# A change to a kernel

A Trainium2 kernel in raw Bass. Each change is traced through the code before it is run; then its result is given, and at the end why.

## The inputs

From the reference program:

~~~python
D_MODEL = 1024
BATCH = 1
SEQ = 1024
DEPTH = 1
DEC_BATCH = 8
DEC_SEQ = 4
PAST_LEN = 512
PAGE_SIZE = 128
N_BRANCH = 4
BRANCH_W = D_MODEL // 4
H_A = 4
HD_A = BRANCH_W // H_A
Q_BLOCK = 128
SB_BIAS_INIT = -8.0
H_B = 4
DK_B = BRANCH_W // H_B
DV_B = BRANCH_W // H_B
CHUNK_B = 64
W_C = BRANCH_W
H_C = 4
CONV_C = 4
RG_C = 8.0
W_D = BRANCH_W
POOL_WINDOWS = (2, 4, 8, 16)
POOL_G = len(POOL_WINDOWS)
POOL_HIST = max(POOL_WINDOWS) - 1
D_FF = 2816
CONV_F = 3
D_PLE = 256
EPS = 1e-6
IN_SIZES = (BRANCH_W,) * 10 + (N_BRANCH * D_MODEL,)
F32 = jnp.float32
kernel_name = 'hybrid_sb_hgrn2_rglru_pool_decoder_step'
~~~

The reference program's inputs, by name, type and shape:

~~~text
x_prompt: float32 [1, 1024, 1024]
x_sample: float32 [8, 4, 1024]
cache_k: float32 [1, 40, 128, 4, 64]
cache_v: float32 [1, 40, 128, 4, 64]
state_hgrn: float32 [1, 8, 4, 64, 64]
state_rglru_h: float32 [1, 8, 256]
state_rglru_conv: float32 [1, 8, 3, 256]
state_pool: float32 [1, 8, 15, 256]
state_ffn_conv: float32 [1, 8, 2, 5632]
page_table: int32 [8, 4]
p_prompt: float32 [1, 1, 1024, 256]
p_sample: float32 [1, 8, 4, 256]
norm_mix: float32 [1, 1024]
w_in: float32 [1, 1024, 6656]
q_norm: float32 [1, 64]
k_norm: float32 [1, 64]
sb_bias: float32 [1, 4]
lb_logits: float32 [1, 256]
hgrn_norm: float32 [1, 64]
conv_c_w: float32 [1, 4, 256]
conv_c_b: float32 [1, 256]
w_rg_a: float32 [1, 4, 64, 64]
b_rg_a: float32 [1, 256]
w_rg_x: float32 [1, 4, 64, 64]
b_rg_x: float32 [1, 256]
lam: float32 [1, 256]
w_pool: float32 [1, 4, 64, 64]
pool_scale: float32 [1, 256]
w_branch: float32 [1, 4, 256, 1024]
w_out: float32 [1, 1024, 1024]
norm_ffn: float32 [1, 1024]
w_up: float32 [1, 1024, 5632]
conv_f_w: float32 [1, 3, 5632]
conv_f_b: float32 [1, 5632]
w_down: float32 [1, 2816, 1024]
norm_ple: float32 [1, 1024]
w_ple_gate: float32 [1, 1024, 1024]
w_ple: float32 [1, 256, 1024]
~~~

## The kernel

This version passes the check below. Parts that the changes do not touch are left out, as marked.

~~~python
from contextlib import ExitStack
import numpy as np
import concourse.bass as bass
from concourse import mybir
F32 = mybir.dt.float32
F32R = mybir.dt.float32r
I32 = mybir.dt.int32
ALU = mybir.AluOpType
ACT = mybir.ActivationFunctionType
ds = bass.ds
P = 128
D = 1024
SEQ = 1024
DB, DL = 8, 4
NS = DB * DL
T = SEQ + NS
KD = D // P
# ... lines 18 to 23 left out
NF = FF // P
DPLE = 256
KP = DPLE // P
# ... lines 27 to 29 left out
SPAN = T // 3
SPANS = tuple((g * SPAN, SPAN) for g in range(3))
# ... lines 32 to 60 left out
UP = KD // 2
PLE = UP + NF
FIRST_D, FIRST_N = 5, 16
DOWN_BANKS = (0, 1, 2, 6, 7, 3, 4, 5)
# ... lines 65 to 82 left out
FILL_STEPS = {s: j for j, s in enumerate((0, 2, 6, 8, 12, 14, 16, 18, 20, 22, 24, 28, 30))}
# ... lines 84 to 93 left out
def parts(place):
    first = 0
    for name, n in PLACES:
        if name == place:
            return range(first, first + n)
        first += n
# ... lines 100 to 108 left out
class Link:
# ... lines 110 to 112 left out
        for ins in inss:
# ... lines 114 to 116 left out
    def rounds(self, times, body):
        first = self.n
        body(0)
        per = self.n - first
        with self.eng.Fori(1, times) as i:
            self.base, self.n = i * per, first
            body(i)
            assert self.n == first + per
        self.base, self.n = 0, first + times * per
def rounds(eng, times, body):
    body(0)
    with eng.Fori(1, times) as i:
        body(i)
def wait_prior(eng, sem, value):
    if not isinstance(value, int) or value > 0:
        eng.wait_ge(sem, value)
def program(nc, a, o):
    with ExitStack() as ctx:
# ... lines 135 to 137 left out
        def S(name):
            if name not in sems:
                sems[name] = ctx.enter_context(nc.semaphore(name))
            return sems[name]
# ... lines 142 to 154 left out
        Z = BIG[:, 0:16 * T].rearrange("p (c t) -> p c t", c=16)
# ... lines 156 to 186 left out
        xs = Region().take(KD, T)
# ... lines 188 to 256 left out
        X, raw = Z[:, 0:KD, :], Z[:, KD:2 * KD, :]
# ... lines 258 to 279 left out
        Gh, Gl = rounded("Gh", R0, 2, T), rounded("Gl", R0 + 2 * T, 2, T)
        Dh, Dl = rounded("Dh", R0 + 4 * T, 2, KD, P), rounded("Dl", R0 + 4 * T + 2 * KD * P, 2, KD, P)
# ... lines 282 to 284 left out
        dSS, sigp, yout = Y[:, 1], V, Y
        fhist = small[:, 0:32]
        def psb(b):
            return ps[b // 3][:, (b % 3) * 512:(b % 3) * 512 + SPAN] if b < 6 else pst[b - 6][:, 0:SPAN]
# ... lines 289 to 301 left out
        def _(sp):
            sp.dma_start(zw[:, 0], a["wz"][0]).then_inc(S("zk_in0"), 16)
            sp.dma_start(par[:], a["par"]).then_inc(S("params_in"), 16)
            for k in range(KD):
                sp.dma_start(xs[:, k, :], a["x"][k]).then_inc(S(f"x_in{X_SEMS[k]}"), 16)
# ... lines 307 to 324 left out
            outs = 0
            def out(name, src, idx=None):
                nonlocal outs
                dst = o[name] if idx is None else o[name][idx]
                sp.dma_start(dst, src).then_inc(S("stored"), 16)
                outs += 16
# ... lines 331 to 338 left out
            for i in range(2):
                sp.dma_start(o["pool_s"][i][:, :, HIST - DL:], Z[:, XD + i, SEQ:T].rearrange("p (b t) -> p b t", b=DB))\
                    .then_inc(S("stored"), 16)
                sp.dma_start(o["pool_s"][i][:, :, 0:HIST - DL], a["phist"][i][:, :, DL:]).then_inc(S("stored"), 16)
                outs += 32
            out("pool_p", Z[:, XD:XD + 2, SEQ - HIST:SEQ])
            sp.wait_ge(S("stored"), outs)
# ... lines 346 to 354 left out
            for i in range(2):
# ... lines 356 to 368 left out
                sp.wait_ge(S("stored"), outs)
# ... lines 370 to 376 left out
            def page_in(n):
                src, dst = ("ck", kp) if n < DB else ("cv", vp)
                bb = PV_ORDER[n % DB]
                for g in range(PAGES):
                    page = sp.value_load(pt[0:1, bb * PAGES + g:bb * PAGES + g + 1], min_val=0, max_val=39)
                    sp.dma_start(dst[n % 4][:, g], a[src][ds(page, 1)].rearrange(
# ... lines 383 to 390 left out
            def early_gate(i, u):
                src = gates[i * EARLY + TURN_OF[u] + QKS] if isinstance(i, int) else \
                    gates[ds(i * EARLY + (TURN_OF[u] + QKS), 1)].rearrange("o p t -> (o p) t")
                sp.dma_start(SIG[:, SIG_OF[u]], src).then_inc(S(f"early_in{u}"), 16)
            def late_weights(i, v):
                src = a["wgl"][i, v] if isinstance(i, int) else a["wgl"][ds(i, 1), v].rearrange("o p k m -> (o p) k m")
                sp.dma_start(uraw[:, v % 2], src).then_inc(S(f"uw_in{v % 2}"), 16)
            def branch_weights(i, q):
                src = a["wb"][q] if isinstance(i, int) else \
                    a["wb"][ds(i * 2 + q, 1)].rearrange("o p n k m -> (o p) n k m")
# ... lines 401 to 408 left out
            sp.wait_ge(S("stored"), outs)
# ... lines 410 to 426 left out
            with sp.Fori(1, 4) as i:
                sp.wait_ge(S("m_added"), i * 8 - 4)
                sp.dma_start(mixes[ds(i * 2, 1)].rearrange("o p t -> (o p) t"), SIG[:, SIG_OF[3]])\
# ... lines 430 to 440 left out
                sp.dma_start(mixes[ds(i * 2 + 1, 1)].rearrange("o p t -> (o p) t"), SIG[:, SIG_OF[7]])\
# ... lines 442 to 453 left out
            def tiles(r, src):
                for half in range(2):
                    if isinstance(r, int) and r == 0:
# ... lines 457 to 460 left out
            def outer(name, i, half):
                x = a[name]
                return x[i * 2 + half] if isinstance(i, int) else x[ds(i * 2 + half, 1)].rearrange("o p k m -> (o p) k m")
            def up_weights(c):
                tiles(c + UP, lambda half: a["wu"][c, :, half] if isinstance(c, int) else
                      a["wu"][ds(c, 1), :, half].rearrange("o p k m -> (o p) k m"))
# ... lines 467 to 469 left out
            for q in range(2):
                sp.dma_start(X[:, q, :], a["x"][q]).then_inc(S(f"x_in{q}"), 16)
            with sp.Fori(1, 4) as i:
                tiles(i, lambda half: outer("wo", i, half))
                for q in range(2):
                    sp.wait_ge(S(f"x_in{q}"), i * 16 + 16)
                    sp.dma_start(X[:, ds(i * 2 + q, 1), :], a["x"][ds(i * 2 + q, 1)].rearrange("o p t -> p o t"))\
                        .then_inc(S(f"x_in{q}"), 16)
            up_weights(0)
            up_weights(1)
            sp.wait_ge(S("n2_h"), 8)
            sp.dma_start(draw, a["wd"][0]).then_inc(S("d_in"), 16)
            with sp.Fori(1, 11) as i:
                up_weights(i * 2)
                sp.wait_ge(S("d_lo"), i)
                sp.dma_start(draw, a["wd"][ds(i, 1)].rearrange("o p k d m -> (o p) k d m")).then_inc(S("d_in"), 16)
                up_weights(i * 2 + 1)
            def gate_weights(i):
                tiles(i + PLE, lambda half: outer("wpg", i, half))
            gate_weights(0)
            sp.wait_ge(S("d_lo"), NF // 2 + 2)
            sp.dma_start(draw, a["wpl"]).then_inc(S("d_in"), 16)
            sp.wait_ge(S("g_ready"), NF - 1)
            sp.dma_start(V, a["pe"]).then_inc(S("pe_in"), 16)
            sp.wait_ge(S("d_added"), 11 * PIECES)
# ... lines 495 to 503 stand in the diff
                ins = None
                for k in range(kk):
                    for g, (t0, n) in enumerate(SPANS):
                        ins = nc.tensor.matmul(psb(3 * out + g), w[:, k], rhs[:, k, t0:t0 + n],
                                               start=first and k == 0, stop=last and k == kk - 1)
                return ins
            def whole(out, w, rhs, first=True, last=True):
                for g, (t0, n) in enumerate(SPANS):
                    ins = nc.tensor.matmul(psb(3 * out + g), w, rhs[:, t0:t0 + n], start=first, stop=last)
                return ins
            def fill(p, halves=(0, 1)):
                u, part = divmod(p, 3)
                if 0 in halves:
                    if part == 0:
                        pe.wait_ge(S("w_lo"), ZB + u + 1)
                    if fill_before(p):
                        pe.wait_ge(S("gate_out"), fill_before(p))
                for k in range(4 * halves[0], 4 * halves[-1] + 4):
                    for w, x in ((Uh, Hh), (Uh, Hl), (Ul, Hh)):
                        ins = nc.tensor.matmul(psb(fill_bank(p)), w[:, u % 2, k], x[:, k, part * PART:part * PART + PART],
                                               start=(k == 0 and w is Uh and x is Hh), stop=(k == KD - 1 and w is Ul))
                if 1 in halves:
                    ins.then_inc(S("gate_done"), 1)
            def dense3(out, w, x, kk, ready=None, between=None):
                for k in range(kk):
                    if ready == "mixed":
                        if k == MIX_POOL:
                            pe.wait_ge(S("mix_lo4"), 1)
                        else:
                            pe.wait_ge(S("mix_lo"), k + int(k < MIX_POOL))
                    elif ready is not None:
                        pe.wait_ge(S(ready[0]), ready[1] + k + 1)
                    for wp, xp in ((0, 0), (0, 1), (1, 0)):
                        for g, (t0, n) in enumerate(SPANS):
                            ins = nc.tensor.matmul(psb(3 * out + g), w[wp][:, k], x[xp][k][:, t0:t0 + n],
                                                   start=(k == 0 and wp == xp), stop=(k == kk - 1 and wp == 1))
                    if between is not None and k == between[0]:
                        between[1]()
                return ins
            def chunks(x):
                return [x[:, k] for k in range(x.shape[1])]
            normed_x = ([nh(k) for k in range(KD)], chunks(Fl))
            for k in range(KD):
                if k == KD - 2:
                    pe.wait_ge(S(f"x_in{X_SEMS[-1]}"), X_COUNTS[-1])
                    pe.wait_ge(S("n1_ss"), 8)
                    for g, (t0, n) in enumerate(SPANS):
                        if g == 2:
                            pe.wait_ge(S("n1_ln"), 1)
                        nc.tensor.matmul(pst[g % 2][:, 0:n], cc("mean"), SS[:, t0:t0 + n], start=True, stop=True)\
# ... lines 554 to 565 left out
            def block_z(user):
                r = RING.index(user)
                pe.wait_ge(S("w_lo"), r + 1)
                dense3(slot_of(user), (Uh[:, r % 2], Ul[:, r % 2]), (chunks(Hh), chunks(Hl)), KD)\
# ... lines 570 to 583 left out
            for k in range(KD):
                pe.wait_ge(S("h_lo"), k + 1)
                for s in range(2):
# ... lines 587 to 589 left out
                    for w, x in ((Uh, Hh), (Uh, Hl), (Ul, Hh)):
                        for g, (t0, n) in enumerate(SPANS):
                            ins = nc.tensor.matmul(psb(3 * s + g), w[:, s, k], x[:, k, t0:t0 + n],
                                                   start=(k == 0 and w is Uh and x is Hh),
                                                   stop=(k == KD - 1 and w is Ul))
# ... lines 595 to 745 left out
            def transposes(s):
# ... lines 747 to 749 left out
                for g in range(TURNS[s], TURNS[s + 1]):
# ... lines 751 to 755 left out
                    if n is None and j0:
                        ins = nc.tensor.transpose(pst[g % 2][0:NS, 0:P], beta[:, PAST:PAST + NS], cc("ident"))
                    else:
                        for j in range(j0, min(j0 + 4, PAGES if n is None else n // 4 + 1)):
# ... lines 760 to 825 left out
            for s in range(ITEMS + 2):
                n = head_of(s - 2) if 2 <= s else None
                if n is not None and n % 2:
# ... lines 829 to 839 left out
                if ahead is not None and ahead % 2 == 0 and ahead // 2 >= SHORT:
# ... lines 841 to 847 left out
            def gate_piece(ks):
                for k in ks:
                    for w, x in ((Uh, Hh), (Uh, Hl), (Ul, Hh)):
                        for g, (t0, n) in enumerate(SPANS):
                            ins = nc.tensor.matmul(psb(3 + g), w[:, 0, k], x[:, k, t0:t0 + n],
                                                   start=(k == 0 and w is Uh and x is Hh),
                                                   stop=(k == KD - 1 and w is Ul))
# ... lines 855 to 865 left out
            def m_round(i):
                for u in range(8):
# ... lines 868 to 873 left out
                    if v >= 0 and (i or v):
# ... lines 875 to 879 left out
                        dense3(gate_slot(i), (Uh[:, v % 2], Ul[:, v % 2]), (chunks(Hh), chunks(Hl)), KD)\
# ... lines 881 to 888 left out
                    dense3(m_slot(i, u), (mwh[:, q, n], mwl[:, q, n]),
                           (chunks(Bh[:, 2 * n:2 * n + 2]), chunks(Bl[:, at:at + 2])), 2)\
# ... lines 891 to 898 left out
            for c in range(KD):
# ... lines 900 to 903 left out
                dense3(q, (Uh[:, q], Ul[:, q]), (chunks(Hh), chunks(Ml)), KD, "mixed" if c == 0 else None)\
                    .then_inc(S(f"u_done{q}"), 1)
            pe.wait_ge(S("r_added"), KD - 1)
            pe.wait_ge(S("r_ss"), KD - 1)
            whole(0, cc("mean"), nSS, last=False).then_inc(S("norm_sum"), 1)
            def last_square():
                pe.wait_ge(S("r_sq"), KD)
                whole(0, cc("mean"), nSQ7, first=False).then_inc(S("norm_sum"), 1)
            def half_piece(n, kk):
                d, (t0, m) = n // 3, SPANS[n % 3]
                for w, x in ((Dh, Gh), (Dh, Gl), (Dl, Gh)):
                    ins = nc.tensor.matmul(psb(DOWN_BANKS[n % 8]), w[:, kk, d], x[:, kk, t0:t0 + m],
                                           start=(kk == 0 and w is Dh and x is Gh), stop=(kk == 1 and w is Dl))
# ... lines 917 to 931 left out
            def up(i, q, half):
                first = isinstance(i, int) and i == 0
                pe.wait_ge(S("w_lo"), i * 4 + (ULO + 2 * UP + 2 * q + half + 1))
                if first and q == 0:
# ... lines 936 to 941 left out
                elif first:
                    pe.wait_ge(S(f"u_free{1 - half}"), 1)
                else:
                    done = PIECES if not isinstance(i, int) else FIRST_N
                    last = max(n for n in range(done) if DOWN_BANKS[n % 8] // 3 == half)
                    pe.wait_ge(S("d_added"), i * PIECES + (last + 1 - PIECES))
                    if isinstance(i, int):
                        pe.wait_ge(S(f"u_free{half}"), i * 2 + 1)
                first_block = first and q == half == 0
                dense3(1 - half if first and q == 0 else half, (Uh[:, half], Ul[:, half]), normed_x, KD,
                       ("n2_h", 0) if first_block else None, (5, last_square) if first_block else None)\
                    .then_inc(S(f"u_done{half}"), 1)
            def u_round(i):
                for q in range(2):
                    for half in range(2):
                        up(i, q, half)
                    if q == 0 and not isinstance(i, int):
                        down(i - 1, range(PIECES))
            rounds(pe, 10, u_round)
# ... lines 961 to 970 left out
                    pe.wait_ge(S("u_free1"), 22)
                ins = half_piece(n, 0)
            ins.then_inc(S("g_free"), 1)
            for n in range(FIRST_N, PIECES):
                half_piece(n, 1)
            pe.wait_ge(S("d_lo"), 12)
            for n in range(8):
                pe.wait_ge(S("d_added"), 10 * PIECES + (n - 7))
                half_piece(n, 0)
            pe.wait_ge(S("g_ready"), NF - 1)
            for n in range(8):
                half_piece(n, 1)
            for n in range(8, PIECES):
                if n == 3 * FIRST_D:
                    pe.wait_ge(S("d_lo"), 13)
                pe.wait_ge(S("d_added"), 10 * PIECES + (n - 7))
                half_piece(n, 0)
                half_piece(n, 1)
            def final_sums():
                pe.wait_ge(S("d_added"), 11 * PIECES)
                pe.wait_ge(S("r_ss"), 2 * KD - 2)
                pe.wait_ge(S("r_sq"), 2 * KD)
                for g, (t0, n) in enumerate(SPANS):
                    if g == 2:
                        pe.wait_ge(S("n1_ln"), 5)
# ... lines 996 to 1010 stand in the diff
                        pe.wait_ge(S("p_gfree"), i * 2 + q)
                    first_block = first and q == 0
                    if first_block:
# ... lines 1014 to 1020 stand in the diff
            link = Link(act, S("act_chain"))
            def rstd(src, dst):
                link(nc.scalar.activation(spans(dst), src, ACT.Ln, bias=epsc))
                return nc.scalar.activation(dst, dst, ACT.Exp, scale=-0.5)
            epsc = small[:, 90:91]
            act.wait_ge(S("lam_steps"), 1)
            for k in range(KD):
                act.wait_ge(S(f"x_in{X_SEMS[k]}"), X_COUNTS[k])
                if k >= 2:
                    act.wait_ge(S("n1_ss"), k - 1)
                nc.scalar.activation(SQ[:, k % 2], xs[:, k, :], ACT.Square).then_inc(S("n1_sq"), 1)
            act.preload_act_table_set("natural_log_exp_and_others")
            for g, (t0, n) in enumerate(SPANS):
                act.wait_ge(S("norm_sum"), g + 1)
                nc.scalar.activation(RS[:, t0:t0 + n], pst[g % 2][:, 0:n], ACT.Ln, bias=epsc).then_inc(S("n1_ln"), 1)
            act.wait_ge(S("n1_ln"), 3)
            nc.scalar.activation(RS, RS, ACT.Exp, scale=-0.5).then_inc(S("norm_rs"), 1)
            act.wait_ge(S("lam_steps"), 2)
            nc.scalar.activation(small[:, 4:6], small[:, 2:4], ACT.Exp, scale=-1.0).then_inc(S("c_exp"), 1)
            for k in range(KD):
                if k == 2:
                    for i in range(2):
                        act.wait_ge(S("zc_done"), KD + i)
                        nc.scalar.activation(spans(XC[:, i]), slab(i), ACT.Copy).then_inc(S(f"z_free{i}"), 1)
                act.wait_ge(S("h_n"), k + 1)
                nc.scalar.activation(Hh[:, k], xs[:, k, :], ACT.Copy).then_inc(S("h_hi"), 1)
# ... lines 1047 to 1052 left out
            def rates(i):
                if i:
                    act.wait_ge(S("c_scanned"), i)
                for g, (dst, bias) in enumerate(((cR, "b_rg_a"), (cI, "b_rg_x"))):
# ... lines 1057 to 1070 left out
            def turned_v(n):
                for g in range(3):
                    m = 3 * n + g
                    act.wait_ge(S("vt_done"), m + 1)
                    j, t0, nt, w = (n + 2) % 4, 4 * g, (4, 4, 1)[g], (P, P, NS)[g]
                    nc.scalar.activation(VT[0:w, t0:t0 + nt, j * P:j * P + P],
# ... lines 1077 to 1107 left out
            def gate_out(p):
# ... lines 1109 to 1111 left out
                nc.scalar.activation(gstage[:, p % 2], psb(fill_bank(p)), ACT.Copy).then_inc(S("gate_out"), 1)
# ... lines 1113 to 1146 left out
            for i in range(2):
# ... lines 1148 to 1162 left out
                for l, m in enumerate(LEVELS):
# ... lines 1164 to 1208 left out
            def sticks(s):
# ... lines 1210 to 1212 left out
                if n is None:
# ... lines 1214 to 1226 left out
            def turned(s):
                n = head_of(s)
                for g in range(TURNS[s], TURNS[s + 1]):
                    j0 = 4 * (g - TURNS[s])
                    act.wait_ge(S("a_tdone"), g + 1)
                    if n is None:
# ... lines 1233 to 1273 left out
            def m_round(i, last=False):
                first = isinstance(i, int) and i == 0
                for u in range(8):
                    if first and u < 4:
# ... lines 1278 to 1290 left out
                    if u == 5 and not last:
                        branch_high(i + 1, 0)
                if not last:
# ... lines 1294 to 1310 left out
            def spread(c, scale, done):
                link(nc.scalar.activation(raw[:, c], X[:, c], ACT.Copy, scale=pc(scale, c)))
# ... lines 1313 to 1315 left out
            for c in range(KD):
                q = c % 2
                act.wait_ge(S(f"u_done{q}"), c // 2 + 1)
# ... lines 1319 to 1324 left out
                nc.scalar.activation(nSQ if c < KD - 1 else nSQ7, X[:, c], ACT.Square).then_inc(S("r_sq"), 1)
# ... lines 1326 to 1332 left out
            def u_round(i, last=False):
                def at(x, q):
                    c = i * 2 + q
                    return x[:, c:c + 1] if isinstance(i, int) else x[:, ds(c, 1)]
                for q in range(2):
                    for half in range(2):
                        act.wait_ge(S(f"u_free{half}"), i * 2 + (q + 1))
                        if half == 0:
                            if q or not isinstance(i, int) or i:
                                act.wait_ge(S("split_raw" if last and q else "g_ready"), i * 2 + q)
# ... lines 1343 to 1356 left out
                        if not (last and q):
                            tile_high(i * 2 + (UP + q + 1), half)
                        if q == 1 and half == 0:
                            act.wait_ge(S("d_in"), i * 16 + 16)
                            if last:
                                act.wait_ge(S("d_done"), 9 * PIECES + FIRST_N)
                                nc.scalar.activation(Dh[:, :, 0:FIRST_D], draw[:, :, 0:FIRST_D], ACT.Copy)\
                                    .then_inc(S("d_hi"), 1)
                            else:
                                wait_prior(act, S("d_done"), i * PIECES)
                                nc.scalar.activation(Dh, draw, ACT.Copy).then_inc(S("d_hi"), 1)
                    act.wait_ge(S("u_tapped"), i * 2 + (q + 1))
                    nc.scalar.activation(V[:, 0], V[:, 0], ACT.Gelu_apprx_tanh).then_inc(S("u_gelu"), 1)
                    for half in (range(2) if last and q else range(0) if last else (q,)):
                        act.wait_ge(S("split_raw"), i * 2 + (half + 1))
                        if last and half:
                            act.wait_ge(S("d_done"), 10 * PIECES)
                        elif last:
                            act.wait_ge(S("g_free"), 1)
                        nc.scalar.activation(Gh[:, half], dSQ if last and not half else V[:, 0], ACT.Copy)\
                            .then_inc(S("split_hi"), 1)
            link.rounds(10, u_round)
            u_round(10, True)
            act.preload_act_table_set("natural_log_exp_and_others")
            for q in range(2):
                tile_high(PLE, q)
            act.wait_ge(S("d_done"), 10 * PIECES)
            nc.scalar.activation(Dh[:, :, FIRST_D:KD], draw[:, :, FIRST_D:KD], ACT.Copy).then_inc(S("d_hi"), 1)
            for d in range(KD):
# ... lines 1386 to 1389 left out
                nc.scalar.activation(dSQ, X[:, d, :], ACT.Square).then_inc(S("r_sq"), 1)
            act.wait_ge(S("d_in"), 16 * (NF // 2 + 1))
            act.wait_ge(S("d_done"), 11 * PIECES)
            for q in range(2):
                nc.scalar.activation(Dh[:, :, q:q + 1], draw[:, :, q:q + 1], ACT.Copy).then_inc(S("d_hi"), 1)
            act.wait_ge(S("pe_in"), 16)
            nc.scalar.activation(Gh, V, ACT.Copy).then_inc(S("mix_hi"), 1)
            for g, (t0, n) in enumerate(SPANS):
                act.wait_ge(S("norm_sum"), 6 + g)
                nc.scalar.activation(nRS[:, t0:t0 + n], pst[g % 2][:, 0:n], ACT.Ln, bias=epsc).then_inc(S("n1_ln"), 1)
            act.wait_ge(S("n1_ln"), 7)
            nc.scalar.activation(nRS, nRS, ACT.Exp, scale=-0.5).then_inc(S("norm_rs"), 1)
            def p_round(i, last=False):
                for q in range(2):
                    act.wait_ge(S("p_gate"), i * 2 + (q + 1))
                    if not last:
                        act.wait_ge(S(f"uw_in{q}"), i * 16 + 16 * (4 * LATES[q] + PLE + 3))
                        nc.scalar.activation(Uh[:, q], uraw[:, q], ACT.Copy).then_inc(S("late_hi"), 1)
                    act.wait_ge(S("p_gfree"), i * 2 + (q + 1))
                    nc.scalar.activation(sigp[:, q], sigp[:, q], ACT.Sigmoid).then_inc(S("p_sig"), 1)
                    if not last:
                        act.wait_ge(S(f"u_done{q}"), i + (PLE + 1))
                        src = draw[:, :, q + 2:q + 3] if isinstance(i, int) else draw[:, :, ds(i * 2 + (q + 2), 1)]
                        nc.scalar.activation(Dh[:, :, q:q + 1], src, ACT.Copy).then_inc(S("d_hi"), 1)
            rounds(act, 3, p_round)
            p_round(3, True)
        @block.vector
        def _(dve):
# ... lines 1418 to 1421 left out
            for k in range(KD):
                dve.wait_ge(S(f"x_in{X_SEMS[k]}"), X_COUNTS[k])
                v.tensor_scalar(Hu[:, k, :], xs[:, k, :], pc("norm_mix", k), None, ALU.mult).then_inc(S("n1_x"), 1)
# ... lines 1425 to 1427 left out
                else:
                    dve.wait_ge(S("n1_ss"), k)
                    v.tensor_tensor(SS, SS, SQ[:, k % 2], ALU.add).then_inc(S("n1_ss"), 1)
            link(v.tensor_scalar(small[:, 0:2], pc("lam", 0, 2), -1.0, 0.0, ALU.mult, ALU.max))
            v.scalar_tensor_tensor(small[:, 2:4], small[:, 0:2], 2.0, pc("lam", 0, 2), ALU.mult, ALU.add)\
# ... lines 1433 to 1435 left out
            def h_norm(k):
                v.tensor_tensor(xs[:, k, :], Hu[:, k, :], RS, ALU.mult).then_inc(S("h_n"), 1)
            def h_low(k):
                dve.wait_ge(S("h_hi"), k + 1)
                dve.wait_ge(S("zc_done"), k + 1 if k < KD - 1 else KD + 1)
                v.tensor_tensor(Hl[:, k], xs[:, k, :], Hh[:, k].bitcast(F32), ALU.subtract).then_inc(S("h_lo"), 1)
# ... lines 1442 to 1451 left out
            link(v.tensor_scalar(p_, e_, 2.0, None, ALU.add))
# ... lines 1453 to 1456 left out
            for n in range(7, 0, -1):
                link(v.scalar_tensor_tensor(p_, p_, 1.0 / (2 * n + 1), s2, ALU.add, ALU.mult))
            link(v.tensor_scalar(p_, p_, 1.0, 2.0, ALU.add, ALU.mult))
            link(v.tensor_tensor(p_, p_, s_, ALU.mult))
            link(v.tensor_tensor(p_, p_, small[:, 0:2], ALU.add))
# ... lines 1462 to 1465 left out
            for i in range(2):
# ... lines 1467 to 1471 left out
                ys = y[:, SEQ:T].rearrange("p (b t) -> p b t", b=DB)
                link(v.tensor_scalar(y[:, 0:SEQ], x[:, 0:SEQ], w[3], pc("conv_c_b", i), ALU.mult, ALU.add),
                     v.tensor_scalar(ys, cext[:, :, 3:7], w[3], pc("conv_c_b", i), ALU.mult, ALU.add))
                for j in (2, 1, 0):
                    d = 3 - j
                    link(v.scalar_tensor_tensor(y[:, d:SEQ], x[:, 0:SEQ - d], w[j], y[:, d:SEQ], ALU.mult, ALU.add),
                         v.scalar_tensor_tensor(ys, cext[:, :, j:j + 4], w[j], ys, ALU.mult, ALU.add))
                dve.sem_inc(S("cd_ready"), 1)
            for i in range(2):
# ... lines 1481 to 1490 left out
                for w in ((1, 2), (1, 2, 4, 8))[i]:
                    top = w == (2, 8)[i]
                    if top:
                        link(v.tensor_tensor(dst[HD:P, 2 * w - 1:EXT], src[HD:P, 2 * w - 1:EXT],
                                             src[HD:P, w - 1:EXT - w], ALU.add),
                             v.tensor_copy(dst[0:HD, HIST:EXT], src[0:HD, HIST:EXT]))
                    else:
                        link(v.tensor_tensor(dst[:, 2 * w - 1:EXT], src[:, 2 * w - 1:EXT], src[:, w - 1:EXT - w],
                                             ALU.add))
# ... lines 1500 to 1510 left out
            for i in range(2):
                dve.wait_ge(S("c_a"), 2 * i + 2)
                v.scalar_tensor_tensor(cB, cB, 1.0, cR, ALU.add, ALU.mult).then_inc(S("c_1ma2"), 1)
# ... lines 1514 to 1518 left out
                link(v.tensor_tensor(u0, u0, small[:, 24:32], ALU.add), v.memset(a0, 0.0))
                link(v.tensor_tensor_scan(cX[:, i], cA, cI, 0.0, ALU.mult, ALU.add))
# ... lines 1521 to 1530 left out
            for i in range(2):
# ... lines 1532 to 1537 left out
                v.tensor_tensor_scan(b, rmask, b, 0.0, ALU.mult, ALU.add).then_inc(S("b_pre"), 1)
# ... lines 1539 to 1571 left out
                def prompt_states():
                    dve.wait_ge(S("b_ufree"), 2 * i + 1)
                    link(v.tensor_copy(Sall[:, 0, :], UBp[:, 0, :]))
                    for c in range(1, NCH):
                        link(v.scalar_tensor_tensor(Sall[:, c, :], Sall[:, c - 1, :], bdec[:, c:c + 1], UBp[:, c, :],
                                                    ALU.mult, ALU.add))
                def sample_states():
                    dve.wait_ge(S("b_ufree"), 2 * i + 2)
                    dve.wait_ge(S("s0_in"), 16 * (i + 1))
                    for bb in range(DB):
                        v.scalar_tensor_tensor(vbd[:, bb, :], S0[:, bb, :], bdec[:, 8 + bb:9 + bb], vbd[:, bb, :],
                                               ALU.mult, ALU.add).then_inc(S("b_states"), 1)
# ... lines 1584 to 1673 left out
            for s in range(ITEMS):
# ... lines 1675 to 1678 left out
                if n is None:
# ... lines 1680 to 1687 left out
                if n is not None and n % 4 == 1 and n > 4:
# ... lines 1689 to 1693 left out
                if s - 1 == SCORES_AT[1]:
                    dve.wait_ge(S("as_sc"), 2)
                    dve.wait_ge(S("as_out"), 1)
                    v.tensor_tensor(sc[:, 0:PAST], sc[:, 0:PAST], ps[1][:, 1024:1024 + PAST], ALU.add)\
# ... lines 1698 to 1715 left out
            def m_round(i, last=False):
                first = isinstance(i, int) and i == 0
                if first:
                    row_low(0)
                    row_low(1)
                for u in range(8):
                    n = u % 4
                    if last and u == 7:
# ... lines 1724 to 1736 left out
                    else:
                        dst = ACC if n < 3 else MIX[:, KD - 1] if last and u == 7 else sig
                        v.tensor_tensor(dst, ACC, sig, ALU.add).then_inc(S("m_added"), 1)
                        dve.wait_ge(S("m_added"), i * 8 + (u + 1))
                    if first and u < 2:
# ... lines 1742 to 1748 left out
                v.tensor_tensor(Fl[:, c], raw[:, c], nh(c).bitcast(F32), ALU.subtract).then_inc(S("n2_h"), 1)
            for c in range(KD):
                q = c % 2
                dve.wait_ge(S(f"x_in{q}"), 16 * (c // 2) + 32)
                dve.wait_ge(S(f"u_done{q}"), c // 2 + 1)
                v.tensor_tensor(spans(X[:, c]), spans(X[:, c]), slab(q), ALU.add).then_inc(S("r_added"), 1)
                low(c, 0)
                if c < KD - 1:
# ... lines 1757 to 1759 left out
                    else:
                        dve.wait_ge(S("r_ss"), c)
                        v.tensor_tensor(nSS, nSS, nSQ, ALU.add).then_inc(S("r_ss"), 1)
            def add_down(n):
                x = X[:, n // 3, (n % 3) * SPAN:(n % 3) * SPAN + SPAN]
                v.tensor_tensor(x, x, psb(DOWN_BANKS[n % 8]), ALU.add).then_inc(S("d_added"), 1)
            dve.wait_ge(S("tables_in"), 64)
            def u_round(i):
                first, last = isinstance(i, int) and i == 0, isinstance(i, int) and i == 10
                for q in range(2):
                    fp = small[:, 64:72]
                    if first or q and not last:
                        at, end = 0, 0
                    else:
                        at, end = FIRST_N * q, FIRST_N if last and not q else PIECES
                    def add_some(n):
                        nonlocal at
                        for _ in range(min(n, end - at)):
                            dve.wait_ge(S("d_done"), i * PIECES + (at + 1 - PIECES))
                            add_down(at)
                            at += 1
                    for half in range(2):
                        dve.wait_ge(S(f"u_done{half}"), i * 2 + (UP + q + 1))
                        if q or not first:
                            dve.wait_ge(S(f"u_read{half}"), i * 4 + 2 * q)
                        elif half == 0:
                            dve.wait_ge(S("norm_rs"), 2)
                        y, x = V[:, half], Y[:, half]
                        v.tensor_tensor(spans(x), slab(1 - half if first and q == 0 else half), spans(nRS),
                                        ALU.mult).then_inc(S(f"u_free{half}"), 1)
                        if half and not q:
                            add_some(2)
                        dve.wait_ge(S("u_tap"), i * 4 + (2 * q + half + 1))
                        w0, w1 = fp[:, 4 * half:4 * half + 1], fp[:, 4 * half + 1:4 * half + 2]
                        ys, xs = y[:, SEQ:T].rearrange("p (b t) -> p b t", b=DB), x[:, SEQ:T].rearrange("p (b t) -> p b t", b=DB)
                        fh = fhist.rearrange("p (h b t) -> p h b t", h=2, b=DB)[:, half]
                        def tap(w, back):
                            return v.scalar_tensor_tensor(y[:, back:SEQ], x[:, 0:SEQ - back], w, y[:, back:SEQ], ALU.mult,
                                                          ALU.add)
                        link(tap(w1, 1),
                             v.scalar_tensor_tensor(ys[:, :, 1:], xs[:, :, 0:3], w1, ys[:, :, 1:], ALU.mult, ALU.add),
                             v.scalar_tensor_tensor(ys[:, :, 0:1], fh[:, :, 1:2], w1, ys[:, :, 0:1], ALU.mult,
# ... lines 1802 to 1810 stand in the diff
                        add_some(PIECES)
                    dve.wait_ge(S("u_gelu"), i * 2 + (q + 1))
                    v.tensor_tensor(dSQ if last and not q else V[:, 0], V[:, 0], V[:, 1], ALU.mult)\
                        .then_inc(S("split_raw"), 1)
                    if not last or q:
                        add_some(5)
                        dve.wait_ge(S("split_hi"), i * 2 + (q + 1))
                        v.tensor_tensor(Gl[:, q], V[:, 0], Gh[:, q].bitcast(F32), ALU.subtract)\
                            .then_inc(S("g_ready"), 1)
                        add_some(PIECES)
            link.rounds(10, u_round)
            u_round(10)
            def square_sum(d):
                dve.wait_ge(S("r_sq"), KD + d + 1)
                if d == 0:
                    v.tensor_copy(dSS, dSQ).then_inc(S("r_ss"), 1)
                else:
                    dve.wait_ge(S("r_ss"), KD - 1 + d)
                    v.tensor_tensor(dSS, dSS, dSQ, ALU.add).then_inc(S("r_ss"), 1)
            dve.wait_ge(S("u_read1"), 44)
            for d in range(KD):
                for n in range(3 * d, 3 * d + 3):
                    dve.wait_ge(S("d_done"), 10 * PIECES + n + 1)
                    add_down(n)
                if d:
# ... lines 1836 to 1856 stand in the diff
            def split(r_):
                s_ = r_ % 2
                if r_ < 2:
                    pool.wait_ge(S(f"uw_in{s_}"), 16)
                else:
                    pool.wait_ge(S(f"raw_in{s_}"), 16 * (r_ // 2))
                if r_ >= 2:
                    if r_ - 2 < ZB:
                        pool.wait_ge(S("z_done"), r_ - 1)
                    else:
                        pool.wait_ge(S("gate_done"), 3 * (r_ - 1 - ZB))
                nc.gpsimd.tensor_copy(Uh[:, s_], uraw[:, s_]).then_inc(S("w_hi"), 1)
                pool.wait_ge(S("w_hi"), r_ + 1)
                nc.gpsimd.tensor_tensor(Ul[:, s_], uraw[:, s_], Uh[:, s_].bitcast(F32), ALU.subtract)\
                    .then_inc(S("w_lo"), 1)
                if r_ + 2 < ZB + FILLS:
                    pool.wait_ge(S("w_lo"), r_ + 1)
                    src = a["wz"][r_ + 4] if r_ + 2 < ZB + QKS else a["wge"][r_ + 2 - ZB - QKS]
                    pool.dma_start(uraw[:, s_], src).then_inc(S(f"raw_in{s_}"), 16)
            for r_ in range(ZB + FILLS):
                split(r_)
            def first_late(v):
                pool.wait_ge(S(f"uw_in{v}"), 32)
                pool.wait_ge(S("gate_done"), 3 * (FILLS - 1 + v))
                nc.gpsimd.tensor_copy(Uh[:, v], uraw[:, v]).then_inc(S("w_hi"), 1)
                pool.wait_ge(S("w_hi"), SPLITS + v + 1)
# ... lines 1883 to 1893 left out
            def late_round(i, last=False):
                for v in range(2 if isinstance(i, int) and i == 0 else 0, LATE):
# ... lines 1896 to 1898 left out
                if not last:
                    branch_low(i + 1, 0)
            branch_low(0, 0)
            rounds(pool, 3, late_round)
            late_round(3, True)
            def tile_low(r, half):
                if isinstance(r, int) and r == half == 0:
                    pool.wait_ge(S("first_hi"), 1)
                else:
                    pool.wait_ge(S("late_hi"), r * 2 + (4 * LATE + half - 2))
                nc.gpsimd.tensor_tensor(Ul[:, half], uraw[:, half], Uh[:, half].bitcast(F32), ALU.subtract)\
                    .then_inc(S("w_lo"), 1)
            def o_low(i):
                for half in range(2):
                    tile_low(i, half)
                    if isinstance(i, int) and half == 0:
                        pool.wait_ge(S("mix_hi"), MIX_POOL + 1)
                        nc.gpsimd.tensor_tensor(Ml[:, MIX_POOL], MIX[:, MIX_POOL], Hh[:, MIX_POOL].bitcast(F32),
                                                ALU.subtract).then_inc(S("mix_lo4"), 1)
            rounds(pool, UP + 1, o_low)
            def w_round(i, last=False):
                for half in range(2):
                    tile_low(i * 2 + (UP + 1), half)
                if not last:
                    tile_low(i * 2 + (UP + 2), 0)
                pool.wait_ge(S("d_hi"), i + 1)
                if last:
                    nc.gpsimd.tensor_tensor(Dl[:, :, 0:FIRST_D], draw[:, :, 0:FIRST_D],
# ... lines 1927 to 1932 stand in the diff
                        .then_inc(S("d_lo"), 1)
                else:
                    nc.gpsimd.tensor_tensor(Dl, draw, Dh.bitcast(F32), ALU.subtract).then_inc(S("d_lo"), 1)
                if not last:
                    tile_low(i * 2 + (UP + 2), 1)
            rounds(pool, 10, w_round)
# ... lines 1939 to 1945 stand in the diff
                        .then_inc(S("d_lo"), 1)
# ... lines 1947 to 1954 stand in the diff
                    pool.dma_start(dst, yout[:, q]).then_inc(S(f"y_out{q}"), 16)
            p_low(0)
# ... lines 1957 to 1963 stand in the diff
         ("ffn_out", (P, NF, 2, 18))]
def constants():
    con = np.zeros((P, NCON), np.float32)
    def put(name, x):
        con[:x.shape[0], CON[name]:CON[name] + x.shape[1]] = x
    i = np.arange(P)
    head = i // HD
    put("ident", np.eye(P))
    put("mean", np.full((P, P), 1.0 / D))
    put("headmean", (head[:, None] == head[None]) / HD)
    put("bd", head[:, None] == head[None])
    put("strict", i[None] < i[:, None])
    put("notstrict", i[None] >= i[:, None])
    j = np.arange(NS)
    new = (i[:, None] // 16 == j[None] // DL) & (j[None] % DL < i[:, None] % DL)
    put("newkeys", new)
    put("notnewkeys", ~new)
    win = np.array([[2, 8], [4, 16]])[head]
    put("invw", 1.0 / win)
    t = np.arange(HIST)
    for k in range(2):
        con[:, CON["corr"] + k * HIST:CON["corr"] + (k + 1) * HIST] = \
            win[:, k:k + 1] / np.minimum(t[None] + 1, win[:, k:k + 1])
    put("batch", j[:, None] // DL == np.arange(DB)[None])
    masks = np.zeros((P, NL, P), np.int32)
    s, t = i[:, None], i[None]
    for n, m in enumerate(LEVELS):
# ... lines 1991 to 1993 left out
def kernel(**inputs):
# ... lines 1995 to 2035 left out
    arrays = {
# ... lines 2037 to 2042 left out
        "wpg": weights(x["w_ple_gate"][0]), "wpl": x["w_ple"][0].reshape(KP, P, KD, P).transpose(1, 0, 2, 3),
# ... lines 2044 to 2055 left out
    ins = {k[3:]: nc.dram_tensor(k, v.shape, mybir.dt.from_np(v.dtype), kind="ExternalInput").ap()
           for k, v in arrays.items()}
    outs = {n: nc.dram_tensor(f"out_{n}", s, F32, kind="ExternalOutput").ap() for n, s in _OUTS}
    program(nc, ins, outs)
# ... lines 2060 to 2079 left out
~~~

## The check

Each version is built for the chip and then run in the instruction-level simulator with its race detector on. The run must end, and the outputs must be finite and agree with the reference within bounds. A version can fail by a data race, a semaphore race, a deadlock, NaN or inf, wrong values, a read of memory that it has not written, or a refusal by the build. The simulator fills memory that was never written with NaN and refuses most reads of bytes that still belong to an earlier tile.

## Change 1, to the kernel above

~~~diff
--- before.py
+++ after.py
@@ -495,9 +495,13 @@
             out("ffn_out", FO[:])
             with sp.Fori(1, 4) as i:
                 gate_weights(i)
+            for g, (t0, n) in enumerate(SPANS):
+                sp.wait_ge(S("y_ready"), KD + g)
+                sp.dma_start(o["y"][KD - 1][:, t0:t0 + n], yout[:, 1, t0:t0 + n]).then_inc(S("stored"), 16)
+                outs += 16
             sp.wait_ge(S("stored"), outs)
             sp.wait_ge(S("y_out0"), 64)
-            sp.wait_ge(S("y_out1"), 64)
+            sp.wait_ge(S("y_out1"), 48)
         @block.tensor
         def _(pe):
             def dense(out, w, rhs, kk, first=True, last=True):
@@ -996,15 +1000,24 @@
                     nc.tensor.matmul(pst[g % 2][:, 0:n], cc("mean"), dSS[:, t0:t0 + n], start=True, stop=False)
                     nc.tensor.matmul(pst[g % 2][:, 0:n], cc("mean"), dSQ[:, t0:t0 + n], start=False, stop=True)\
                         .then_inc(S("norm_sum"), 1)
-            def embedding(i, q):
+            def embedding(i, q, last=False):
                 pe.wait_ge(S("d_lo"), i * 2 + (NF // 2 + q + 3))
-                if q or not isinstance(i, int):
+                if q or not isinstance(i, int) or i:
                     pe.wait_ge(S("p_efree"), i * 2 + q)
                 else:
                     pe.wait_ge(S("g_ready"), NF)
-                dense3(1, (Dh[:, :, q], Dl[:, :, q]), (chunks(Gh), chunks(Gl)), KP).then_inc(S(f"u_done{q}"), 1)
-            def p_round(i):
-                first = isinstance(i, int)
+                if last:
+                    for g, (t0, n) in enumerate(SPANS):
+                        for k in range(KP):
+                            for w, x in ((Dh, Gh), (Dh, Gl), (Dl, Gh)):
+                                ins = nc.tensor.matmul(psb(3 + g), w[:, k, q], x[:, k, t0:t0 + n],
+                                                       start=(k == 0 and w is Dh and x is Gh),
+                                                       stop=(k == KP - 1 and w is Dl))
+                        ins.then_inc(S(f"u_done{q}"), 1)
+                else:
+                    dense3(1, (Dh[:, :, q], Dl[:, :, q]), (chunks(Gh), chunks(Gl)), KP).then_inc(S(f"u_done{q}"), 1)
+            def p_round(i, last=False):
+                first = isinstance(i, int) and i == 0
                 for q in range(2):
                     pe.wait_ge(S("w_lo"), i * 2 + (ULO + 2 * PLE + q + 1))
                     if q or not first:
@@ -1014,7 +1027,9 @@
                         pe.wait_ge(S("d_added"), 10 * PIECES + 19)
                     dense3(0, (Uh[:, q], Ul[:, q]), normed_x, KD, ("n2_h", KD) if first_block else None,
                            (KD - 1, final_sums) if first_block else None).then_inc(S("p_gate"), 1)
-                    embedding(i, q)
+                    embedding(i, q, last and q == 1)
+            rounds(pe, 3, p_round)
+            p_round(3, True)
             rounds(pe, 4, p_round)
         @block.scalar
         def _(act):
@@ -1802,9 +1817,12 @@
                                                     ALU.add))
                         if half and not q:
                             add_some(2)
-                        link(tap(w0, 2),
-                             v.scalar_tensor_tensor(ys[:, :, 2:], xs[:, :, 0:2], w0, ys[:, :, 2:], ALU.mult, ALU.add),
-                             v.scalar_tensor_tensor(ys[:, :, 0:2], fh, w0, ys[:, :, 0:2], ALU.mult, ALU.add))
+                        samples = (
+                            v.scalar_tensor_tensor(ys[:, :, 2:], xs[:, :, 0:2], w0, ys[:, :, 2:], ALU.mult, ALU.add),
+                            v.scalar_tensor_tensor(ys[:, :, 0:2], fh, w0, ys[:, :, 0:2], ALU.mult, ALU.add))
+                        link(*samples, tap(w0, 2))
+                        if last and q and half:
+                            add_some(3)
                         if half == 0:
                             dve.sem_inc(S("u_tapped"), 1)
                     if not q:
@@ -1836,21 +1854,33 @@
                     low(d - 1, KD)
                     square_sum(d - 1)
             low(KD - 1, KD)
-            def p_round(i):
+            def p_round(i, last=False):
                 for q in range(2):
                     c = i * 2 + q
-                    if isinstance(i, int) and q == 0:
+                    if isinstance(i, int) and i == 0 and q == 0:
                         dve.wait_ge(S("g_ready"), NF)
                         dve.wait_ge(S("norm_rs"), 3)
                     dve.wait_ge(S("p_gate"), i * 2 + (q + 1))
                     v.tensor_tensor(spans(sigp[:, q]), slab(0), spans(nRS), ALU.mult).then_inc(S("p_gfree"), 1)
                     dve.wait_ge(S("p_sig"), i * 2 + (q + 1))
+                    x = X[:, c:c + 1, :] if isinstance(i, int) else X[:, ds(c, 1), :]
+                    if last and q:
+                        dve.wait_ge(S("y_out1"), i * 16)
+                        for g, (t0, n) in enumerate(SPANS):
+                            s = sigp[:, q, t0:t0 + n]
+                            dve.wait_ge(S("u_done1"), i + (PLE + 1 + g))
+                            v.tensor_tensor(s, s, psb(3 + g), ALU.mult).then_inc(S("p_efree"), 1)
+                            dve.wait_ge(S("p_efree"), i * 2 + (q + 1 + g))
+                            v.tensor_tensor(yout[:, q, t0:t0 + n], X[:, c, t0:t0 + n], s, ALU.add)\
+                                .then_inc(S("y_ready"), 1)
+                        continue
                     dve.wait_ge(S(f"u_done{q}"), i + (PLE + 1))
                     v.tensor_tensor(spans(sigp[:, q]), spans(sigp[:, q]), slab(1), ALU.mult).then_inc(S("p_efree"), 1)
                     dve.wait_ge(S("p_efree"), i * 2 + (q + 1))
                     wait_prior(dve, S(f"y_out{q}"), i * 16)
-                    x = X[:, c:c + 1, :] if isinstance(i, int) else X[:, ds(c, 1), :]
                     v.tensor_tensor(yout[:, q:q + 1, :], x, sigp[:, q:q + 1, :], ALU.add).then_inc(S("y_ready"), 1)
+            rounds(dve, 3, p_round)
+            p_round(3, True)
             rounds(dve, 4, p_round)
         @block.gpsimd
         def _(pool):
@@ -1927,6 +1957,7 @@
                                             Dh[:, :, 0:FIRST_D].bitcast(F32), ALU.subtract).then_inc(S("d_lo"), 1)
                     pool.wait_ge(S("split_hi"), NF - 1)
                     nc.gpsimd.tensor_tensor(Gl[:, 0], dSQ, Gh[:, 0].bitcast(F32), ALU.subtract).then_inc(S("d_lo"), 1)
+                    tile_low(PLE, 0)
                     pool.wait_ge(S("d_hi"), 12)
                     nc.gpsimd.tensor_tensor(Dl[:, :, FIRST_D:KD], draw[:, :, FIRST_D:KD],
                                             Dh[:, :, FIRST_D:KD].bitcast(F32), ALU.subtract)\
@@ -1939,7 +1970,8 @@
             w_round(10, True)
             def p_low(i):
                 for q in range(2):
-                    tile_low(i + PLE, q)
+                    if q or not isinstance(i, int):
+                        tile_low(i + PLE, q)
                     pool.wait_ge(S("d_hi"), i * 2 + (NF // 2 + q + 2))
                     src = draw[:, :, q:q + 1] if isinstance(i, int) else draw[:, :, ds(i * 2 + q, 1)]
                     nc.gpsimd.tensor_tensor(Dl[:, :, q:q + 1], src, Dh[:, :, q:q + 1].bitcast(F32), ALU.subtract)\
@@ -1947,8 +1979,8 @@
                 if isinstance(i, int):
                     pool.wait_ge(S("mix_hi"), KD + 1)
                     nc.gpsimd.tensor_tensor(Gl, V, Gh.bitcast(F32), ALU.subtract).then_inc(S("g_ready"), 1)
-            def y_round(i):
-                for q in range(2):
+            def y_round(i, qs=(0, 1)):
+                for q in qs:
                     pool.wait_ge(S("y_ready"), i * 2 + (q + 1))
                     dst = (o["y"][i * 2 + q] if isinstance(i, int) else
                            o["y"][ds(i * 2 + q, 1)].rearrange("o p t -> (o p) t"))
@@ -1957,7 +1989,7 @@
             with pool.Fori(1, 4) as i:
                 p_low(i)
                 y_round(i - 1)
-            y_round(3)
+            y_round(3, (0,))
 _OUTS = [("y", (KD, P, T)), ("k_cm", (P, 2, T)), ("v_p", (P, NCH, HW)), ("v_s", (NS, HW)),
          ("hgrn_p", (2, P, P)), ("hgrn_s", (2, P, DB, P)), ("h_p", (P, 2)), ("h_s", (P, 2, DB)),
          ("convc_p", (P, 2, 3)), ("convc_s", (2, P, DB, 3)), ("pool_p", (P, 2, HIST)), ("pool_s", (2, P, DB, HIST)),
~~~

### Trace

1. Hunks in order.
   - SP: three stores of `o["y"][KD - 1]` pieces on `y_ready` KD+g; the final `y_out1` wait falls from 64 to 48.
   - PE `embedding`: a `last` form issues `u_done1` once per span, PSUM banks 3, 4, 5; `first` becomes `i == 0`.
   - PE tail: `rounds(pe, 3, p_round)` and `p_round(3, True)` are added; the line `rounds(pe, 4, p_round)` is an unmarked context line.
   - DVE `u_round`: tap order changed, `add_some(3)` added when `last and q and half`.
   - DVE `p_round`: a per-span last branch on `sigp`, `yout`, `p_efree`, `y_ready`; two lines added ahead of the context line `rounds(dve, 4, p_round)`.
   - Pool: `tile_low(PLE, 0)` moved into the last `w_round`; `p_low(0)` skips it; `y_round(3, (0,))`.

2. SP and Pool counts. DVE's first pass raises `y_ready` once for each of c = 0..6, then three times, reaching 10. SP waits for 8, 9, 10, which match the three pieces. Pool's `y_round(3, (0,))` waits for 7. `y_out1` gets increments for i = 0, 1, 2 only, 48 in all, matching SP's wait and DVE's `y_out1` wait of 3*16. These counts agree.

3. Moved `tile_low`. PLE = UP + 22, and the last `w_round` has i = 10, so its two halves are r = 20 + UP + 1 = PLE - 1. The added call is next in the `w_lo` order. Could it block Pool before something ACT needs? It waits for ACT's `tile_high(PLE, 0)`, which ACT issues after `u_round(10, True)` and before the twelfth `d_hi`. ACT's printed waits there, `split_raw`, `g_free` and `d_done` 10*PIECES, do not need the Pool instruction that follows. PE's printed half-pieces 16 onward come before its `d_lo` 12 wait, so `d_done` is not held by it. No cycle appears.

4. DVE taps. `samples` writes columns from SEQ on (`ys` 2: and 0:2), and `tap(w0, 2)` writes `y[:, 2:SEQ]`. The outputs are disjoint and the earlier `link` on w1 stays in front. `add_some(3)` advances `at` from FIRST_N = 16 and waits for `d_done` 9*PIECES + at + 1. PE can produce these without anything from later in that DVE round: `u_free1` 22 is already posted. The order closes.

5. The last embedding. For i = 3, q = 1, PE raises `u_done1` three times; DVE waits i+PLE+1+g, which is PLE+4, +5, +6. Round 3's first increment brings it to PLE+4 because rounds 0..2 gave PLE+1..PLE+3. DVE reads bank 3 while PE writes 4: different banks, which the Trainium skill's PSUM page says do not collide. Within this branch each read is ordered behind its own span.

6. The PE tail as it now stands is
   `rounds(pe, 3, p_round)` / `p_round(3, True)` / `rounds(pe, 4, p_round)`.
   The first two lines already make eight gate tiles: i = 0, 1, 2, then 3. The third runs `p_round(0)` again and then i = 1, 2, 3. Does any wait hold it back? At i = 0, q = 0 the second time: `w_lo` ULO+2*PLE+1 was met long ago; `if q or not first` is false, so no `p_gfree` wait is made; `d_added` 10*PIECES+19 and the `n2_h` waits inside `dense3` are met. Nothing stops PE from starting `dense3(0, ...)`, which starts new accumulation groups in slot 0, banks 0 to 2.

7. Who reads slot 0 at that moment? In the first pass's last tile, i = 3, q = 1, PE raises `p_gate` to 8. DVE then executes
   `v.tensor_tensor(spans(sigp[:, q]), slab(0), spans(nRS), ALU.mult).then_inc(S("p_gfree"), 1)`,
   raising `p_gfree` to 8. Between that `p_gate` and the second pass, PE waits in `embedding(3, 1, True)` only for `d_lo` and `p_efree` 7. DVE gives `p_efree` 7 in q = 0, before the slot 0 read of q = 1. PE never waits for `p_gfree` 8 or above: the highest request in the repeated rounds is i*2+q = 7. Thus PE's write of banks 0 to 2 and DVE's read of those banks are unordered. The embedding's matmuls may delay PE in time, but time is not an ordering.

8. Slot 1 has the same trouble. The repeated `embedding(0, 0)` waits for `g_ready` NF, already met, and writes banks 3 to 5. DVE's first-pass final reads `psb(3 + g)` are waiting on `p_sig` 8 and on ACT's sigmoid. The repeated PE path waits for no `p_efree` 8, 9 or 10. Writes and reads of the same banks are again unordered.

9. DVE's own tail repeats too: `rounds(dve, 3, p_round)`, `p_round(3, True)`, `rounds(dve, 4, p_round)`. In the repeat, `p_gate` 1, `p_sig` 1 and `u_done0` PLE+1 are stale and already met, so it reads slots 0 and 1 without ordering against PE's second writes. With i = 0, `wait_prior(dve, S("y_out0"), 0)` emits no wait, so DVE rewrites `yout[:, 0]` while Pool's fourth `y_out0` DMA may be reading it. For q = 1 it rewrites `yout[:, 1]` while SP's three stores may be reading it; no wait there names `stored`.

10. Could a hang come first? Every wait in the repeated PE and DVE rounds asks for a value the first pass already reached: `p_gfree` up to 7, `p_efree` up to 7, `p_gate` up to 8, `y_out0` and `y_out1` up to 48. ACT's `rounds(act, 3, p_round)` and `p_round(3, True)` run once and need only first-pass values. No engine is stuck. Could it be a semaphore race instead? `p_gate` and `u_done` are raised by PE alone, `p_efree` and `y_ready` by DVE alone, so each count climbs in one engine's order; the unordered things are the memory accesses.

11. Weighing: the repeated p rounds on PE and DVE overwrite PSUM slots 0 and 1 and `yout` with no wait against the final readers. This lack of ordering holds on every schedule. Wrong values in `y` are possible but come after it. The forecast is a data race, first seen at the PSUM slots.

Verdict before the run: it fails with a data race (chance of passing: 3 in 100).

### Result

The version failed with a data race.

~~~text
PsumBankConflict: PSUM bank conflict (core 0): DVE READ(ps0) and the earlier PE WRITE(ps0) both use PSUM bank 0, partitions 0-31, and nothing orders them: the earlier instruction is PE instruction #11161 and engine DVE is only synchronized with PE instructions through #11142.
Prior Instruction I-9655 :  PE Matmult wait:S[n2_h]>=9 out=[dt.float32@ps0_set:[[1536, 128], [1, 352]]] in=[dt.float32r@Nh_59_set:[[7392, 128], [1, 352]], dt.float32r@Uh_53_set:[[2048, 128], [1, 128]]] start_tensor_calc=True stop_tensor_calc=False tile_size=(128, 128) tile_position=(0, 0) 
Current Instruction I-13218 : DVE TensorTensor wait:S[p_gate]>=8 out=[dt.float32@H_set+3104:[[8448, 128], [1, 1056]]] in=[dt.float32@ps0_set:[[1536, 128], [512, 3], [1, 352]], dt.float32@H_set+6272:[[8448, 128], [1, 1056]]] op=AluOpType.mult  update:S[p_gfree]++1
~~~

## Trying a fix

Steps 6 and 7 found it: PE I-9655 (`n2_h` 9) is the repeated first block in `ps0`, and DVE I-13218 (`p_gate` 8, raising `p_gfree`) is the last slot 0 read. Both stale `rounds(..., 4, p_round)` calls must go, step 9's DVE repeat included.

~~~diff
--- before.py
+++ after.py
@@ -1031,5 +1031,4 @@
             rounds(pe, 3, p_round)
             p_round(3, True)
-            rounds(pe, 4, p_round)
         @block.scalar
         def _(act):
@@ -1882,5 +1881,4 @@
             rounds(dve, 3, p_round)
             p_round(3, True)
-            rounds(dve, 4, p_round)
         @block.gpsimd
         def _(pool):
~~~

Each engine then makes eight tiles once, so nothing writes slot 0 or slot 1 after its last reader. `p_gate` ends at 8, `p_efree` and `y_ready` at 10, and SP's waits for 8, 9 and 10 match. The remaining risk is a fault that the repeat hid, in the moved `tile_low(PLE, 0)`, the early `add_some(3)` or the span-wise stores; partly left-out lines feed them, but the printed waits close. Chance of passing: 90 in 100.

The patched version passed the check.

The pass confirms that with both surplus calls gone the peeled tail runs in the simulator; the patched version was not run on a chip. The patch cures the fault and gives up no overlap and no part of the change, since each tile is still made once and the span-wise last tile stays. The moved `tile_low(PLE, 0)`, the earlier `add_some(3)` and the reordered taps passed only together with the rest; no run tested one alone.

## Why change 1 failed

One bank and partition range, two engines, no order: that is the message's rule, and the Trainium skill's PSUM page says the hardware does not arbitrate such overlaps. Before the change the tiles were made once, and each after the first waited for `p_gfree` `i * 2 + q`.

A chip could be harmed too (not run): the embedding may space this pair, but DVE's repeated round, with its stale `p_gate` 1, can also read slot 0 while PE rewrites it.

The trace in hindsight. The forecast before the run was right, and steps 6 and 7 decided it.

Step 10 is false in "`p_efree` up to 7": DVE's own repeated wait `i * 2 + (q + 1)` reaches 8. The first pass raises `p_efree` to 10, so the finding of no hang stands.

Step 3 leans on `tile_high`, whose body is left out, and step 4 on `link`, whose body is partly left out. The passing run bears out their findings for the simulator only. The slot 1 and `yout` faults of steps 8 and 9 are not named by the message, so they are likely; the patched version lacks both, because the repeated rounds are gone.

To carry over. When a change peels the last trip out of a counted loop, check that the old full-count call is gone on each engine; here a second pass meets semaphore waits that the first pass already satisfied, and its first tile makes no `p_gfree` wait at all.
